# A change to a kernel

A Trainium2 kernel in raw Bass. Each change is traced through the code before it is run; then its result is given, and at the end why.

## The inputs

From the reference program:

~~~python
D_MODEL = 1024
BATCH = 1
SEQ = 128
DEPTH = 2
DEC_BATCH = 1
DEC_SEQ = 512
PAST_LEN = 128
GRID_W = 64
Q_BLOCK = 128
ROPE_THETA = 10000.0
DIFF_HEADS = 4
DIFF_HEAD_DIM = 64
DIFF_V_DIM = 2 * DIFF_HEAD_DIM
DIFF_QK_WIDTH = DIFF_HEADS * 2 * DIFF_HEAD_DIM
DIFF_WIDTH = DIFF_HEADS * DIFF_V_DIM
GQA_HEADS = 8
GQA_KV_HEADS = 2
GQA_HEAD_DIM = 64
GQA_GROUP = GQA_HEADS // GQA_KV_HEADS
GQA_WIDTH = GQA_HEADS * GQA_HEAD_DIM
GQA_KV_WIDTH = GQA_KV_HEADS * GQA_HEAD_DIM
FOURIER_GROUPS = 4
FOURIER_GROUP_DIM = 128
FOURIER_WIDTH = FOURIER_GROUPS * FOURIER_GROUP_DIM
N_BRANCH = 3
BRANCH_WIDTH = 512
IN_SIZES = (DIFF_QK_WIDTH, DIFF_QK_WIDTH, DIFF_WIDTH, GQA_WIDTH, GQA_KV_WIDTH, GQA_KV_WIDTH,
            FOURIER_WIDTH, N_BRANCH * D_MODEL)
IN_COLS = sum(IN_SIZES)
PEER_HEADS = 8
PEER_KEYS = 128
PEER_EXPERTS = PEER_KEYS * PEER_KEYS
PEER_QUERY_DIM = 128
PEER_HALF = PEER_QUERY_DIM // 2
PEER_TOPK = 16
PEER_CHUNK = 128
DEEPNORM_ALPHA = (2 * DEPTH) ** 0.25
def setup_inputs(seed: int = 0) -> dict:
    key = jax.random.key(seed)
    ks = jax.random.split(key, 24)
    def nrm(k, shape, scale):
        return jax.random.normal(k, shape, jnp.float32) * scale
    d = D_MODEL
    return {
        'x_prompt': nrm(ks[0], (BATCH, SEQ, d), 1.0),
        'x_sample': nrm(ks[1], (DEC_BATCH, DEC_SEQ, d), 1.0),
        'cache_diff_k': nrm(ks[2], (DEC_BATCH, DEPTH, PAST_LEN, DIFF_HEADS, 2 * DIFF_HEAD_DIM), 1.0),
        'cache_diff_v': nrm(ks[3], (DEC_BATCH, DEPTH, PAST_LEN, DIFF_HEADS, DIFF_V_DIM), 1.0),
        'cache_gqa_k': nrm(ks[4], (DEC_BATCH, DEPTH, PAST_LEN, GQA_KV_HEADS, GQA_HEAD_DIM), 1.0),
        'cache_gqa_v': nrm(ks[5], (DEC_BATCH, DEPTH, PAST_LEN, GQA_KV_HEADS, GQA_HEAD_DIM), 1.0),
        'c': nrm(ks[6], (DEC_BATCH, d), 1.0),
        'c_ctx': nrm(ks[7], (d,), 1.0),
        'w_mod': nrm(ks[8], (DEPTH, d, 6 * d), 0.5 * d ** -0.5),
        'b_mod': nrm(ks[9], (DEPTH, 6 * d), 0.01),
        'w_in': nrm(ks[10], (DEPTH, d, IN_COLS), d ** -0.5),
        'diff_lam': nrm(ks[11], (DEPTH, 4, DIFF_HEAD_DIM), 0.1),
        'diff_norm_g': 1.0 + nrm(ks[12], (DEPTH, DIFF_V_DIM), 0.01),
        'q_norm_g': 1.0 + nrm(ks[13], (DEPTH, GQA_HEAD_DIM), 0.01),
        'k_norm_g': 1.0 + nrm(ks[14], (DEPTH, GQA_HEAD_DIM), 0.01),
        'w_branch': nrm(ks[15], (DEPTH, N_BRANCH, BRANCH_WIDTH, d), DEEPNORM_BETA * BRANCH_WIDTH ** -0.5),
        'w_out': nrm(ks[16], (DEPTH, d, d), DEEPNORM_BETA * d ** -0.5),
        'ln_g': 1.0 + nrm(ks[17], (DEPTH, 2, d), 0.01),
        'ln_b': nrm(ks[18], (DEPTH, 2, d), 0.01),
        'peer_wq': nrm(ks[19], (DEPTH, d, PEER_HEADS * PEER_QUERY_DIM), d ** -0.5),
        'peer_subkeys': nrm(ks[20], (DEPTH, PEER_HEADS, 2, PEER_KEYS, PEER_HALF), PEER_HALF ** -0.5),
        'peer_u': nrm(ks[21], (DEPTH, PEER_EXPERTS, d), d ** -0.5),
        'peer_v': nrm(ks[22], (DEPTH, PEER_EXPERTS, d), DEEPNORM_BETA),
    }
def setup_inputs(seed=0):
    import zlib
    import numpy as np
    out = dict(_drawn_inputs(seed))
    spreads = {}
    factors = {'cache_diff_k': 7.599,
     'cache_diff_v': 7.265,
     'cache_gqa_k': 8.0,
     'cache_gqa_v': 8.0,
     'b_mod': 3.993,
     'diff_lam': 8.0,
     'diff_norm_g': 8.0,
     'q_norm_g': 8.0,
     'k_norm_g': 5.68}
    for name, (base, spread) in spreads.items():
        noise = np.random.default_rng([zlib.crc32(name.encode()), seed]).standard_normal(out[name].shape)
        drawn = base * np.exp(spread * noise) if base else spread * noise
        out[name] = __import__('jax').numpy.asarray(drawn.astype(out[name].dtype))
    for name, factor in factors.items():
        out[name] = (out[name] * factor).astype(out[name].dtype)
    return out
~~~

## The kernel

This version passes the check below. Parts that the changes do not touch are left out, as marked.

~~~python
from contextlib import ExitStack
from dataclasses import dataclass
import concourse.bass as bass
from concourse import mybir
from concourse.alu_op_type import AluOpType as ALU
F32 = mybir.dt.float32
F32R = mybir.dt.float32r
U32 = mybir.dt.uint32
BF16 = mybir.dt.bfloat16
ACT = mybir.ActivationFunctionType
AX = mybir.AxisListType
P = 128
D = 1024
KC = D // P
LAYERS = 2
NT = 5
T = NT * P
TILES = ((0, 1, 2), (3, 4))
# ... lines 19 to 33 left out
COLUMNS_AFTER = {2: 2, 5: 3, 8: 4, 10: 5}
# ... lines 35 to 55 left out
N_MOD = 24
N_COL = 6
N_HT = 15
N_HTV = 5
N_XT = 20
# ... lines 61 to 71 left out
N_MG = 48
# ... lines 73 to 84 left out
N_QUAD = ND * QUADS
CODE = 32
# ... lines 87 to 93 stand in the diff
assert all((i + 1) * (j + 1) > TOPK or any(a <= i < a + n and j < w for a, n, w in RECTANGLES)
           for i in range(TOPK) for j in range(TOPK))
# ... lines 96 to 98 left out
PER_TURN = 16
# ... lines 100 to 107 stand in the diff
    pairs: object
    whole: object
# ... lines 110 to 124 left out
def layer_at(l, per_layer, n):
    return l * per_layer + n
def trunk(nc, weights, u_rows, v_rows, consts, match_in, x_in, cond, bcol, rows, lnrows, cache_k, cache_v, x_wait,
          y, new_dk, new_dv, new_gk, new_gv, gate_matrix, gate_splits, code_rows):
    ctx = ExitStack()
    with ctx:
        def sem(name):
            return ctx.enter_context(nc.semaphore(name))
        slab_floats = 53200
        slab_at = -(-nc.sbuf_base // 32) * 32
        ctx.enter_context(nc.sbuf_tensor("slab", [P, slab_floats], F32))
        def at(name, shape, offset, dt=F32):
            size = 1
            for s in shape:
                size *= s
            size = size // 2 if dt == BF16 else size
            assert offset + size <= slab_floats, (name, offset, size)
            t = nc.alloc_sbuf_tensor_at(name, [P] + list(shape), dt, offset=slab_at + 4 * offset)
            return t, offset + -(-size // 8) * 8
        o = 0
        const, o = at("const", [NCONST], o)
        row_at = o
        row, o = at("row", [512], o)
        sidx, _ = at("sidx", [NS, P], row_at, U32)
        sgate, _ = at("sgate", [NS, P], row_at + NS * P)
        bc, o = at("bc", [48], o)
        modc, o = at("modc", [48, 2], o)
# ... lines 152 to 154 left out
        mv, o = at("mv", [NT, 2], o)
        var, o = at("var", [64], o)
# ... lines 157 to 163 stand in the diff
        rneg, o = at("rneg", [2], o)
        steps_at = o
        steps, _ = at("steps", [TOPK, TOPK], steps_at, BF16)
# ... lines 167 to 171 left out
        hT, o = at("hT", [KC, T], o)
# ... lines 173 to 176 left out
        ring_lo, _ = at("ring_lo", [RING, SLOT], ring_at, F32R)
        hT_lo, _ = at("hT_lo", [KC, T], ht_at, F32R)
# ... lines 179 to 197 left out
        ckb, _ = at("ckb", [640], ck_at)
        tmp_at = ck_at + 1024
        o = tmp_at
        lamp, _ = at("lamp", [2, 64], tmp_at + 4096)
        xn, _ = at("xn", [NT, D], z_at)
        sq, _ = at("sq", [2560], tmp_at)
        ring_4, _ = at("ring_4", [SLOT], ck_at + SLOT)
        ring_4_lo, _ = at("ring_4_lo", [SLOT], ck_at + SLOT, F32R)
        rot, _ = at("rot", [4, 1024], tmp_at)
        in_hi = [at("in_hi0", [SLOT], f_at, F32R)[0],
                 at("in_hi1", [SLOT], tmp_at + 4224, F32R)[0]]
        acs, _ = at("acs", [2, 2, 512], tmp_at)
# ... lines 210 to 216 left out
        oall, _ = at("oall", [NT, 512], z_at)
        mT, t = of_group("mT", KC, k_at)
        sq_out, _ = at("sq_out", [2560], k_at + KC * COLS[0])
        brT, _ = of_group("brT", 8, q_at)
        diag, _ = at("diag", [2, KC, P], t)
        x_mix = x
# ... lines 223 to 225 left out
        mT_lo, _ = of_group("mT_lo", KC, k_at, F32R)
        brT_hi, _ = of_group("brT_hi", 8, q_at, F32R)
        fT_hi, _ = of_group("fT_hi", 4, f_at, F32R)
# ... lines 229 to 235 stand in the diff
        q2_at = o
        qT2, _ = at("qT2", [8, COLS[1]], o)
# ... lines 238 to 247 left out
        code, _ = at("code", [CODE, P], cand_at, BF16)
# ... lines 249 to 254 left out
        sif16, _ = at("sif16", [16, TOPK, TOPK], score_at, BF16)
        cand16, _ = at("cand16", [16, TOPK, TOPK], cand_at, BF16)
# ... lines 257 to 262 left out
        pif, _ = at("pif", [2, P], o, BF16)
# ... lines 264 to 270 left out
        qT2_a, _ = at("qT2_a", [8, COLS[0]], k_at)
        keys_a, _ = at("keys_a", [HEADS, P], f_at)
        work_a, _ = at("work_a", [16, P], q_at)
# ... lines 274 to 276 left out
        cand16_a, _ = at("cand16_a", [16, TOPK, TOPK], cand_a, BF16)
        small_a = cand_a + SLOT
        assert t <= small_a
        sif16_a, _ = at("sif16_a", [16, TOPK, TOPK], arena, BF16)
# ... lines 281 to 302 left out
        mixed, _ = at("mixed", [ND, D], got_at)
        lnr2, _ = at("lnr2", [2, D], half_at[0])
# ... lines 305 to 327 left out
        PS = ctx.enter_context(nc.psum_tensor("PS", [P, 8 * 512], F32))
        def bank(b, a=0, e=512):
            return PS[:, b * 512 + a:b * 512 + e]
# ... lines 331 to 342 left out
        slot_full = [sem(f"slot_full{i}") for i in range(RING + 1)]
# ... lines 344 to 349 stand in the diff
        kv_stored = sem("kv_stored")
# ... lines 351 to 353 left out
        mod_full = sem("mod_full")
# ... lines 355 to 361 stand in the diff
        row_ready = sem("row_ready")
# ... lines 363 to 365 left out
        xT_full = sem("xT_full")
        hT_ready = sem("hT_ready")
        hT_vector = sem("hT_vector")
# ... lines 369 to 378 left out
        lam_sum = sem("lam_sum")
        lam_exp = sem("lam_exp")
# ... lines 381 to 393 left out
        x_away = sem("x_away")
        x_back = [sem(f"x_back{t}") for t in range(NT)]
# ... lines 396 to 408 left out
        mg_full = sem("mg_full")
# ... lines 410 to 448 left out
        got_used = sem("got_used")
# ... lines 450 to 452 left out
        layer_done = sem("layer_done")
        y_stored = sem("y_stored")
# ... lines 455 to 463 left out
        for g in range(2):
            merges = []
            for n in range(6):
                done = 24 * g + 4 * n
# ... lines 468 to 493 left out
        def _(sp):
# ... lines 495 to 501 left out
            def load_hi(l, g):
                if g < 2:
                    sp.wait_ge(out_full, layer_at(l, N_OUT, out_step(0, g + 3)))
                else:
                    sp.wait_ge(mg_full, layer_at(l, N_MG, 24 + 2 * (g - 1)))
# ... lines 507 to 513 left out
            with sp.Fori(0, LAYERS) as l:
# ... lines 515 to 558 left out
                def store_gates(b0, b1, done):
                    sp.dma_start(gate_matrix.rearrange("b p (g n) -> p b g n", g=2 * ND)[:, b0:b1, 2 * ND - 1, :],
                                 stg[:, 1, b0:b1, :, :].rearrange("p b j t -> p b (j t)")).then_inc(done, 16)
# ... lines 562 to 602 left out
                for s in range(2 * NB - 3, 2 * NB):
# ... lines 604 to 608 left out
                    load(l, PEER + s)
                    if s < 2 * NB - 1:
# ... lines 611 to 633 stand in the diff
                    nc.gpsimd.tensor_tensor(ring_lo[:, p, :], ring[:, p, :], in_hi[k % 2][:, :].bitcast(F32),
                                            ALU.subtract).then_inc(in_lo_ready, 1)
                pool.wait_ge(blk_ready, layer_at(l, N_BLK, 2))
                pool.dma_start(one(new_gk).rearrange("o p n -> (o p) n"), zk[:, 0, :]).then_inc(kv_stored, 16)
                pool.wait_ge(z_ready, layer_at(l, N_Z, 5 * 9))
                pool.dma_start(one(new_dk).rearrange("o p n -> (o p) n"), z[:, 0, 0, :]).then_inc(kv_stored, 16)
                pool.dma_start(one(new_dv).rearrange("o p n -> (o p) n"), V[:, 0, 0:512]).then_inc(kv_stored, 16)
                pool.dma_start(one(new_gv).rearrange("o p n -> (o p) n"), V[:, 0, 512:640]).then_inc(kv_stored, 16)
# ... lines 642 to 648 left out
                pool.wait_ge(row_full, layer_at(l, 2, 2))
                pool.dma_start(lnr[:, :, :], lnrows[l * 2:l * 2 + 1].rearrange("o a n -> (o a n)")
# ... lines 651 to 656 stand in the diff
                    pool.wait_ge(sif_ready, layer_at(l, NT, t + 1))
                    nc.gpsimd.tensor_copy(sif16[:, :, :, :], sif[:, :, :].unsqueeze(3).broadcast_to([P, 16, TOPK, TOPK])
                                          ).then_inc(sif16_ready, 1)
                pool.wait_ge(g_stored[0], layer_at(l, 16 * ND, 16 * ND))
                def gather(phase, k):
# ... lines 662 to 666 left out
                    if n >= GB:
                        pool.wait_ge(got_used, layer_at(l, N_GATHER, n - GB + 1))
                    pool.indirect_dma_start(
                        out=got[n % GB], out_offset=None,
                        in_=u_rows[:, :] if phase % 2 == 0 else v_rows[:, :],
                        in_offset=bass.IndirectOffsetOnAxis(ap=sidx[:, phase // 2, k:k + 1], axis=0),
                    ).then_inc(got_full[n % GB], 16)
                for phase in range(PHASES):
                    if phase % 2 == 0:
# ... lines 676 to 682 stand in the diff
            pool.wait_ge(kv_stored, 64 * LAYERS)
        @block.tensor
        def _(pe):
            mm = nc.tensor.matmul
            def group(out, pairs):
                for n, (a, b) in enumerate(pairs):
                    last = mm(out, a, b, start=(n == 0), stop=(n == len(pairs) - 1))
                return last
            def turn(out, in_):
                return nc.tensor.transpose(out, in_, ident)
            def mod_product(slot_w, out):
                w = slot_w.rearrange("p (k n) -> p k n", k=KC)
                for c in range(KC):
# ... lines 696 to 708 stand in the diff
                    mm(out, a_hi, b_lo, start=False, stop=False)
                    return mm(out, a_lo, b_hi, start=False, stop=final)
# ... lines 711 to 728 stand in the diff
                        for h in range(2):
                            j = 10 * part + 2 * t + h
                            if part == 0 and t >= 2:
                                if h == 0:
                                    pe.wait_ge(hT_ready, layer_at(l, N_HT, t - 1))
                                else:
                                    pe.wait_ge(hT_vector, layer_at(l, N_HTV, t - 1))
                            for c in range(4):
# ... lines 737 to 746 stand in the diff
                                pe.wait_ge(modc_ready, layer_at(l, 4, n // 4))
                            modulation(MOD2_SLOT[n], bank(6 + n % 4 // 2, 256 * (n % 2), 256 * (n % 2) + 256))
                def project(k, turns=()):
# ... lines 750 to 752 left out
                    for t in range(NT):
# ... lines 754 to 758 left out
                        for c in range(KC):
# ... lines 760 to 765 stand in the diff
                            pe.wait_ge(blk_ready, layer_at(l, N_BLK, 2))
                            pe.wait_ge(params, layer_at(l, 16 * PARAM_DMAS, 16 * PARAM_DMAS))
# ... lines 768 to 808 left out
                def dft_channels(k):
# ... lines 810 to 813 left out
                    if k == 0:
                        pe.wait_ge(modc_ready, layer_at(l, 4, 4))
# ... lines 816 to 846 left out
                def turn_probs(g, m):
                    t, u = unit(g)
                    src = wd[:, g // 2 % 2, :] if u < 4 else prob[:, 1, m, :]
# ... lines 850 to 852 left out
                    if t == 0:
                        turn(bank(6, 0, P), src[:, 0:P]).then_inc(t_full, 1)
# ... lines 855 to 916 left out
                def merge(group, j):
# ... lines 918 to 933 left out
                    elif group and j < 6:
                        pe.wait_ge(mg_done, layer_at(l, N_MG, 24 + j - 3))
                    elif j >= 2:
                        pe.wait_ge(mg_done, layer_at(l, N_MG, 24 * group + j - 1))
# ... lines 938 to 944 left out
                    src = fT[group] if n == 2 else brT[group][:, 4 * n:4 * n + 4, :]
                    group_sum(y_part, wb[:, :, dc * P:dc * P + P], src).then_inc(mg_full, 1)
                def group_sum(out, a, b):
                    return group(out, [(a[:, c, :], b[:, c, :]) for c in range(4)])
                def project_out(grp):
                    pe.wait_ge(mg_done, layer_at(l, N_MG, 24 * grp + 23))
                    tiles = TILES[grp]
# ... lines 952 to 1015 left out
                for j in range(24):
                    merge(1, j)
                    if j == 3:
# ... lines 1019 to 1022 left out
                        pe.wait_ge(mg_done, layer_at(l, N_MG, 24 + 4))
# ... lines 1024 to 1144 left out
        def _(act):
            A = nc.scalar.activation
# ... lines 1147 to 1161 stand in the diff
                    A(std[:, n0:n], var[:, n0:n], ACT.Sqrt).then_inc(std_ready, 1)
                def modulate(part, tiles):
                    for t in tiles:
                        s = 0 if t == 0 else 1
                        for h in range(1 if part == 0 else 2):
                            j = 10 * part + 2 * t + h
                            act.wait_ge(xT_full, layer_at(l, N_XT, j + 1))
                            b = ln_bank(part, t, h)
                            for c in range(4):
                                k = 4 * h + c
                                q = 24 * part + k
                                last = A(hT[:, k, t * P:t * P + P], bank(b, c * P, c * P + P), ACT.Identity,
                                         bias=modc[:, q, s:s + 1], scale=modc[:, q + 8, s:s + 1])
                            last.then_inc(hT_ready, 1)
                def in_slot_hi(k):
                    if k < N_IN:
# ... lines 1178 to 1201 stand in the diff
                            qk_out(*args)
                        j = 5 * k + t
                        act.wait_ge(z_full, layer_at(l, N_Z, j + 1))
                        src = bank(j % 4, 0, 256)
                        if k < 2:
                            dst = z[:, 0, t, :].rearrange("p (c v d) -> p c v d", c=4, v=2)[:, :, k, :]
                            last = nc.scalar.copy(dst, src.rearrange("p (c d) -> p c d", c=4))
                        elif k == 2:
                            nc.scalar.copy(zk[:, t, :], src[:, 0:P])
                            last = nc.scalar.copy(V[:, t, 512:640], src[:, P:256])
                        else:
                            n = (k - 3) // 2
                            cols = slice(256 * ((k - 3) % 2), 256 * ((k - 3) % 2) + 256)
# ... lines 1215 to 1222 left out
                def qk_out(dst, n, scale=1.0):
                    j = tr[0]
                    act.wait_ge(tr_full, layer_at(l, N_TR, j + 1))
                    src = bank(4 + j % 2, 0, n * P)
                    if dst.ndim == 3:
                        src = src.rearrange("p (c n) -> p c n", c=n)
                    if scale == 1.0:
                        nc.scalar.copy(dst, src).then_inc(tr_ready, 1)
                    else:
                        nc.scalar.mul(dst, src, scale).then_inc(tr_ready, 1)
# ... lines 1233 to 1245 left out
                def dft_out1(k):
                    act.wait_ge(f1_full, layer_at(l, N_F, k + 1))
                    if k == 0:
                        nc.scalar.copy(acs[:, 0, :, :].rearrange("p a n -> p (a n)"), PS[:, 2048:3072]).then_inc(f1_ready, 1)
# ... lines 1250 to 1253 left out
                def dft_out2(k):
                    act.wait_ge(f2_full, layer_at(l, N_F, k + 1))
                    src = bank(6 + k % 2)
                    if k == 0:
                        nc.scalar.copy(fT[0][:, :, 0:P], src.rearrange("p (g n) -> p g n", g=4)).then_inc(f2_ready, 1)
                    else:
                        nc.scalar.copy(fT[0][:, k - 1, P:P + 1], src[:, 0:1])
                        nc.scalar.copy(fT[1][:, k - 1, 0:1], src[:, WAVES - 1:WAVES])
                        nc.scalar.copy(acs[:, k % 2, 1, 0:512 - WAVES], src[:, WAVES:512]).then_inc(f2_edges, 1)
# ... lines 1263 to 1313 left out
                def merged_hi(group, c):
                    act.wait_ge(mg_done, layer_at(l, N_MG, 24 * group + 16 + c + 1))
                    nc.scalar.copy(mT_hi[group][c], mT[group][:, c, :]).then_inc(mT_hi_ready, 1)
                def rows_out(w):
                    act.wait_ge(row_full, layer_at(l, 2, w + 1))
                    nc.scalar.copy((gate1, gate2)[w][:, :, :].rearrange("p s n -> p (s n)"),
                                   PS[:, 2048:4096]).then_inc(row_ready, 1)
                def sigmoids(group, j):
                    act.wait_ge(mg_full, layer_at(l, N_MG, 24 * group + j + 1))
                    if j >= 2:
                        act.wait_ge(mg_done, layer_at(l, N_MG, 24 * group + j - 1))
                    A(sg[:, j % 2, 0:COLS[group]], merge_banks(group, j)[1], ACT.Sigmoid).then_inc(sg_ready, 1)
                    if j % 2 and (group == 0 or j >= 21):
                        slot_hi(group, j // 2 + 2)
# ... lines 1328 to 1335 stand in the diff
                        slot_hi(group, g)
# ... lines 1337 to 1343 left out
                def expand_indices(t, b):
                    act.wait_ge(sif_ready, l * NT + t + 1)
                    nc.scalar.copy(b.sif16[:, :, :, :], b.sif[:, :, :].unsqueeze(3).broadcast_to([P, 16, TOPK, TOPK])
                                   ).then_inc(sif16_ready, 1)
                def exp_best(t, b):
                    act.wait_ge(best_ready, l * NT + t + 1)
                    A(b.pw[:, :, :], b.pv[:, :, :], ACT.Exp).then_inc(exp_ready, 1)
# ... lines 1351 to 1372 left out
                act.wait_ge(mod_ready, layer_at(l, 2, 2))
# ... lines 1374 to 1397 left out
                def late_out(j, k, b, cols):
                    act.wait_ge(q_full, layer_at(l, N_Q, j))
                    nc.scalar.copy(qT2[:, 2 * k:2 * k + 2, cols],
                                   bank(b).rearrange("p (h n) -> p h n", h=2)[:, :, cols]).then_inc(q_ready, 1)
# ... lines 1402 to 1439 left out
                for t in range(ND):
                    if t == ND - 1:
                        split_hi(0, 0)
                    for n in range(QUADS + 1):
# ... lines 1444 to 1451 left out
                        if t == 1 and n == 24:
                            act.wait_ge(sc_full, layer_at(l, NT, NT))
                            nc.scalar.copy(hT_hi[:, :, :], hT[:, :, D0:T]).then_inc(hhi_ready, 1)
# ... lines 1455 to 1459 left out
                def gelu(b, buf_wait=True):
                    for j in range(2):
# ... lines 1462 to 1464 left out
                        A(act_g[:, j, :], bank(j, 0, TD), ACT.Gelu).then_inc(gelu_ready, 1)
# ... lines 1466 to 1470 left out
                def picked_gelu(s):
                    act.wait_ge(picked_ready, layer_at(l, NS, s + 1))
                    A(weight[:, :], picked[:, :], ACT.Gelu).then_inc(picked_act, 1)
# ... lines 1474 to 1500 left out
        def _(dve):
            tt, ts_, copy = nc.vector.tensor_tensor, nc.vector.tensor_scalar, nc.vector.tensor_copy
            stt = nc.vector.scalar_tensor_tensor
            reduce = nc.vector.tensor_reduce
            nc.vector.memset(cnds[:, :, :], 0.0).then_inc(cond_clear, 1)
            for _ in range(2):
# ... lines 1507 to 1519 stand in the diff
                    for t in tiles:
                        for h in range(2):
                            nc.vector.bn_stats(stats[:, t, h, :], src[:, t, 512 * h:512 * h + 512])
                    aggregate(tiles if all_of is None else all_of)
                def aggregate(tiles=range(NT)):
                    a, e = tiles[0], tiles[-1] + 1
                    dve.drain()
                    for t in tiles:
                        nc.vector.bn_aggr(mv[:, t, :], stats[:, t, :, :].rearrange("p a b -> p (a b)"))
                    dve.drain()
                    ts_(var[:, a:e], mv[:, a:e, 1], EPS, None, ALU.add).then_inc(var_ready, 1)
                def inverse_root(k, tiles=range(NT)):
                    a, e = tiles[0], tiles[-1] + 1
# ... lines 1533 to 1535 left out
                def h_low(t):
                    ts = slice(t * P, t * P + P)
                    dve.wait_ge(h_hi_ready, layer_at(l, NT, t + 1))
# ... lines 1539 to 1555 stand in the diff
                dve.drain()
                reduce(lamw[:, 0:2], lamp[:, :, :], AX.X, ALU.add).then_inc(lam_sum, 1)
                dve.wait_ge(lam_exp, l + 1)
                tt(lamw[:, 4:5], lamw[:, 2:3], lamw[:, 3:4], ALU.subtract)
                copy(lamw[:, 6:7], const[:, bass.ds(l * 2 + (C_LAM + 1), 1)])
                dve.drain()
# ... lines 1562 to 1585 stand in the diff
                    c = ropec.unsqueeze(2).broadcast_to([P, 4, heads, 32])
                    s = ropes.unsqueeze(2).broadcast_to([P, 4, heads, 32])
# ... lines 1588 to 1592 left out
                    dve.drain()
                    tt(xe, r[0], r[1], ALU.subtract)
# ... lines 1595 to 1607 stand in the diff
                    tmp = sq[:, 0:64 * n].rearrange("p (n d) -> p n d", d=64)
                    tt(tmp, v, v, ALU.mult)
                    dve.drain()
                    reduce(var[:, n0:n0 + n], tmp, AX.X, ALU.add)
                    dve.drain()
                ts_(var[:, 0:50], var[:, 0:50], 1.0 / 64, EPS, ALU.mult, ALU.add).then_inc(var_ready, 1)
# ... lines 1614 to 1616 left out
                for v, n0, n, g0 in ((gq, 0, 40, 256), (gk, 40, 10, 320)):
                    tt(v, v, rstd[:, n0:n0 + n].unsqueeze(2).broadcast_to([P, n, 64]), ALU.mult)
# ... lines 1619 to 1624 left out
                for buf, done in ((1, 25), (0, 35)):
# ... lines 1626 to 1628 left out
                    dve.wait_ge(z_ready, layer_at(l, N_Z, done))
# ... lines 1630 to 1632 left out
                def waves_out(k):
# ... lines 1634 to 1636 left out
                    tt(fT[1][:, k - 1, 1:2 * P], even[:, ::-1], odd[:, ::-1], ALU.add).then_inc(f2_ready, 1)
# ... lines 1638 to 1644 left out
                def maxima(g):
# ... lines 1646 to 1649 left out
                    reduce(nbias[:, g % 2, :], s, AX.X, ALU.min).then_inc(mx_ready, 1)
                def weights_of(g):
# ... lines 1652 to 1656 left out
                    if g % 2:
                        for m in range(2):
                            ts_(prob[:, 1, m, 0:w], prob[:, 1, m, 0:w], rinv[:, q, m:m + 1], None, ALU.mult).then_inc(w_ready, 1)
# ... lines 1660 to 1665 left out
                    stt(wd[:, b, 0:w], prob[:, 0, 1, 0:w], rneg[:, b:b + 1], prob[:, 0, 0, 0:w],
                        ALU.mult, ALU.add).then_inc(w_ready, 1)
# ... lines 1668 to 1690 left out
                ts_(modc[:, 32:40, :], modc[:, 32:40, :], 1.0, None, ALU.add).then_inc(mod_ready, 1)
# ... lines 1692 to 1703 left out
                def gated(group, j):
                    size = COLS[group]
                    dve.wait_ge(sg_ready, layer_at(l, N_MG, 24 * group + j + 1))
# ... lines 1707 to 1711 left out
                    else:
                        tt(mtmp[:, 0:size], y_part, s, ALU.mult)
                        dve.drain()
                        tt(m, m, mtmp[:, 0:size], ALU.add).then_inc(mg_done, 1)
# ... lines 1716 to 1720 left out
                def mixed_in(group, j):
                    tiles = TILES[group]
                    k, t = j // len(tiles), tiles[0] + j % len(tiles)
                    s = 0 if t == 0 else 1
                    cols = slice(256 * k, 256 * k + 256)
                    if k == 0:
                        dve.wait_ge(x_back[t], 16 * (l + 1))
# ... lines 1728 to 1730 left out
                    stt(x_mix[:, t, cols], x_mix[:, t, cols], ALPHA, otmp[:, j % 2, :], ALU.mult, ALU.add).then_inc(out_done, 1)
# ... lines 1732 to 1750 left out
                ts_(var[:, 0:20], var[:, 0:20], 1.0 / P, EPS, ALU.mult, ALU.add).then_inc(var_ready, 1)
# ... lines 1752 to 1883 left out
                def listed(t):
# ... lines 1885 to 1887 left out
                    tt(sidx[:, t, :], idx_a[:, 0, :], idx_a[:, 1, :], ALU.add).then_inc(sidx_ready, 1)
# ... lines 1889 to 1985 left out
                tt(hT_lo[:, :, D0:T], hT[:, :, D0:T], hT_hi[:, :, :].bitcast(F32), ALU.subtract).then_inc(hlo_ready, 1)
# ... lines 1987 to 1991 left out
                def weigh(b, u, turn):
                    dve.drain()
                    dve.wait_ge(g_loaded[u], 16 * (l * (NB // 2) + turn + 1))
# ... lines 1995 to 2001 left out
                def rows_of(phase, turn, c):
# ... lines 2003 to 2005 left out
                    dve.wait_ge(got_full[c % GB], 16 * (l * (N_GATHER // GB) + turn * (PER_TURN // GB) + (c // GB + 1)))
                    b3 = got[c % GB].rearrange("p (c n) -> p c n", c=KC)
                    if phase % 2 == 0:
                        hs = hT[:, :, s * P:s * P + P]
                        stt(b3, b3, 1.0, hs, ALU.mult, ALU.mult,
                            accum_out=pick16[:, c:c + 1]).then_inc(got_used, 1)
                    else:
                        stt(sums[c % 4], b3, weight16[:, c:c + 1], sums[c % 4], ALU.mult, ALU.add).then_inc(got_used, 1)
# ... lines 2014 to 2058 left out
                for phase in range(PHASES):
# ... lines 2060 to 2071 left out
                    else:
                        if phase == PHASES - 1:
                            dve.wait_ge(v_full, layer_at(l, NB, NB - 1))
                            nc.vector.memset(lamw[:, 10:11], 0.0).then_inc(ring_free, 1)
                        mix_row(phase // 2)
                dve.wait_ge(v_full, layer_at(l, NB, NB))
                nc.vector.memset(lamw[:, 12:13], 0.0).then_inc(ring_free, 1)
# ... lines 2079 to 2083 left out
                for t in range(ND):
                    stt(x[:, NS + t, :], x[:, NS + t, :], ALPHA, mixed[:, t, :], ALU.mult, ALU.add)
                dve.drain()
                for t in range(NS, NT):
                    for h in range(2):
                        nc.vector.bn_stats(stats[:, t, h, :], x[:, t, 512 * h:512 * h + 512])
# ... lines 2090 to 2098 stand in the diff
    ang = 2 * np.pi * ((n[:, None] * n[None, :]) % P) / P
    cos, sin = np.cos(ang) / np.sqrt(f(P)), np.sin(ang) / np.sqrt(f(P))
    tok = np.arange(4 * P)
    freq = np.float32(10000.0) ** (-np.arange(16, dtype=np.float32) / np.float32(16))
    pos = np.concatenate([(tok // 64)[:, None] * freq, (tok % 64)[:, None] * freq], -1).astype(np.float32)
    rc = np.cos(pos.astype(f)).reshape(4, P, 32).transpose(1, 0, 2).reshape(P, P)
    rs = np.sin(pos.astype(f)).reshape(4, P, 32).transpose(1, 0, 2).reshape(P, P)
    lam = []
    for layer in range(LAYERS):
# ... lines 2108 to 2116 stand in the diff
    ang = 2 * np.pi * ((m[:, None] * m[None, :]) % (4 * P)) / (4 * P)
    waves = np.concatenate([np.cos(ang[:, 0:WAVES]), np.sin(ang[:, 1:WAVES - 1])], 1) / np.sqrt(f(4 * P))
    dft = waves.astype(np.float32).reshape(4, P, 4 * P).transpose(1, 0, 2).reshape(P, SLOT)
    bit = (n[:, None] >> np.arange(7)) & 1
    value = 2.0 * (2 * bit - 1) * 0.5 ** np.arange(7)
    own = 1.0 - 2 * bit.sum(1)
    match = np.zeros((4, CODE, 2, 4, P), np.float32)
# ... lines 2124 to 2145 left out
        for group in range(2):
# ... lines 2147 to 2167 left out
def build(nc):
# ... lines 2169 to 2179 left out
    x_wait = dram("x_wait", (LAYERS, NT, P, D), "Internal")
    gate_splits = dram("gate_splits", (2 * N_SPLITS, P, SLOT), "Internal")
    code_rows = dram("code_rows", (P // 4, P, P // 2), "Internal")
    trunk(nc, **ins, **outs, gate_matrix=gate_matrix, x_wait=x_wait, gate_splits=gate_splits, code_rows=code_rows)
def layouts(np, i):
    c = np.ascontiguousarray
    table, dft, match = constants(np)
    rows = np.concatenate([i["diff_lam"].reshape(LAYERS, 256), i["q_norm_g"], i["k_norm_g"], i["diff_norm_g"]], 1)
# ... lines 2188 to 2217 left out
~~~

## The check

Each version is built for the chip and then run in the instruction-level simulator with its race detector on. The run must end, and the outputs must be finite and agree with the reference within bounds. A version can fail by a data race, a semaphore race, a deadlock, NaN or inf, wrong values, a read of memory that it has not written, or a refusal by the build. The simulator fills memory that was never written with NaN and refuses most reads of bytes that still belong to an earlier tile.

## Change 1, to the kernel above

~~~diff
--- before.py
+++ after.py
@@ -87,7 +87,7 @@
 CODE_AT = (2, 1, 3)
 BEST_AFTER = (17, 17)
 N_SPLIT = 2 * NB
-PARAM_DMAS = 4
+PARAM_DMAS = 3
 EXPERTS = KEYS * KEYS
 RECTANGLES = ((0, 1, 16), (1, 2, 8), (3, 4, 4), (7, 9, 2))
 PAIRS = sum(n * w for _, n, w in RECTANGLES)
@@ -100,8 +100,8 @@
 TURNS = P // PER_TURN
 N_GATHER = PHASES * P
 EARLY = 8
-C_ID, C_IOTA, C_COS, C_SIN, C_NSIN, C_ROPEC, C_ROPES, C_ONE, C_LAM, C_BASE, C_SEL = 0, 128, 256, 384, 512, 640, 768, 896, 1024, 1028, 1030
-NCONST = 1032
+C_ID, C_IOTA, C_COS, C_SIN, C_NSIN, C_ROPEC, C_ROPES, C_ONE, C_LAM, C_BASE = 0, 128, 256, 384, 512, 640, 768, 896, 1024, 1028
+NCONST = 1030
 @dataclass
 class Picked:
     work: object
@@ -157,7 +157,6 @@
         std, o = at("std", [64], o)
         rstd, o = at("rstd", [64], o)
         lamw, o = at("lamw", [16], o)
-        modp, o = at("modp", [16, 2], o)
         nbias, o = at("nbias", [2, 2], o)
         rsum, o = at("rsum", [2, 2], o)
         rinv, o = at("rinv", [4, 2], o)
@@ -229,7 +228,7 @@
         mT_hi = [[h[g][:, c, :] for h in (brT_hi, fT_hi) for c in range(4)] for g in range(2)]
         gate1, _ = at("gate1", [2, D], tmp_at + 3840)
         mrow, _ = at("mrow", [1024], slab_floats - 1024)
-        mrow_first, _ = at("mrow_first", [1024], slab_floats - 1024)
+        mrow_first = [mrow, at("mrow_first1", [1024], tmp_at)[0]]
         o = arena
         stg, o = at("stg", [2, NB, 2, 64], o)
         xn2, _ = at("xn2", [ND, D], arena)
@@ -344,6 +343,7 @@
         setup = sem("setup")
         ring_free = sem("ring_free")
         layer_free = sem("layer_free")
+        bc_in = sem("bc_in")
         params = sem("params")
         ln1_rows = sem("ln1_rows")
         ln2_rows = sem("ln2_rows")
@@ -355,7 +355,6 @@
         mrow_ready = sem("mrow_ready")
         col_full = sem("col_full")
         mod_ready = sem("mod_ready")
-        col_kept = sem("col_kept")
         modc_ready = sem("modc_ready")
         diag_ready = sem("diag_ready")
         row_full = sem("row_full")
@@ -611,23 +610,28 @@
                         b = s - (2 * NB - 3) + NB - 2
                         sp.wait_ge(weighed, layer_at(l, NB, b - 1))
                         load_g(b, b % 2)
-            sp.wait_ge(layer_done, LAYERS)
-            sp.dma_start(y.rearrange("t p d -> p t d"), x[:, :, :]).then_inc(y_stored, 16)
-            sp.wait_ge(y_stored, 16)
+            for t in range(NT):
+                sp.wait_ge(layer_done, t + 1)
+                sp.dma_start(y[t], x[:, t, :]).then_inc(y_stored, 16)
+            sp.wait_ge(y_stored, 16 * NT)
         @block.gpsimd
         def _(pool):
             pool.dma_start(cnd[:, :, :], cond.rearrange("p (k s) -> p k s", s=2)).then_inc(cond_in, 16)
-            pool.dma_start(x[:, :, :], x_in.rearrange("t p d -> p t d")).then_inc(setup, 16)
+            for t in range(NT):
+                pool.dma_start(x[:, t, :], x_in[t]).then_inc(x_away, 16)
             pool.dma_start(const[:, :], consts).then_inc(setup, 16)
             for l in range(LAYERS):
                 def one(ap):
                     return ap[l:l + 1]
-                pool.wait_ge(layer_free, l + 1)
-                pool.dma_start(bc[:, :], one(bcol).rearrange("o p n -> (o p) n")).then_inc(params, 16)
+                pool.dma_start(bc[:, :], one(bcol).rearrange("o p n -> (o p) n")).then_inc(bc_in, 16)
+                if l:
+                    pool.wait_ge(got_used, N_GATHER * l)
                 pool.dma_start(row[:, :], one(rows).rearrange("o n -> (o n)").partition_broadcast(P)).then_inc(params, 16)
                 pool.dma_start(ckb[:, :], one(cache_k).rearrange("o p n -> (o p) n")).then_inc(params, 16)
                 pool.dma_start(V[:, 5, :], one(cache_v).rearrange("o p n -> (o p) n")).then_inc(params, 16)
-                pool.dma_start(one(x_wait).rearrange("o t p d -> p (o t) d"), x[:, :, :]).then_inc(x_away, 16)
+                for t in range(NT if l else 0):
+                    pool.wait_ge(layer_free, NT * (l - 1) + t + 1)
+                    pool.dma_start(x_wait[l, t], x[:, t, :]).then_inc(x_away, 16)
                 for k in range(N_IN):
                     p = POSITION[IN_SLOT[k]]
                     pool.wait_ge(in_hi_ready, layer_at(l, N_IN, k + 1))
@@ -651,6 +655,10 @@
                                .partition_broadcast(P)).then_inc(ln1_rows, 16)
                 for g in range(10, 12):
                     slot_lo(g)
+                for group in range(2):
+                    pool.wait_ge(mg_full, layer_at(l, N_MG, 24 * group + 24))
+                    for t in TILES[group]:
+                        pool.dma_start(x_mix[:, t, :], x_wait[l, t] if l else x_in[t]).then_inc(x_back[t], 16)
                 pool.wait_ge(out_full, layer_at(l, N_OUT, N_OUT))
                 pool.dma_start(match[:, :, :].rearrange("p a k -> p (a k)").bitcast(F32), match_in).then_inc(table_full, 16)
                 for t in range(NS + 1, NT):
@@ -676,7 +684,6 @@
                         pool.wait_ge(sidx_ready, layer_at(l, NS, phase // 2 + 1))
                     for k in range(P):
                         gather(phase, k)
-                pool.wait_ge(setup, 32)
                 pool.wait_ge(v_full, layer_at(l, NB, NB))
                 pool.dma_start(lnr2[:, :, :], lnrows[l * 2 + 1:l * 2 + 2].rearrange("o a n -> (o a n)")
                                .partition_broadcast(P)).then_inc(ln2_rows, 16)
@@ -696,13 +703,8 @@
                     g = c % 4
                     last = mm(out[32 * g:32 * g + 32, :], cnds[:, c, :], w[:, c, :], start=(c < 4), stop=(c >= 4))
                 last.then_inc(mod_full, 1)
-            def selected_columns(n, src, out):
-                pe.wait_ge(mrow_ready, n)
-                for k in range(8):
-                    last = mm(out[:, 2 * k:2 * k + 2], src[:, k * P:k * P + P], const[:, C_SEL:C_SEL + 2],
-                              start=True, stop=True)
-                last.then_inc(col_full, 1)
             pe.wait_ge(cond_ready, 1)
+            pe.wait_ge(setup, 16)
             with pe.Fori(0, LAYERS) as l:
                 def three(out, a_hi, a_lo, b_hi, b_lo, first, final):
                     mm(out, a_hi, b_hi, start=first, stop=False)
@@ -711,18 +713,17 @@
                 def modulation(slot, out):
                     wait_slot(pe, l, slot)
                     mod_product(slot_at(slot), out)
-                def mod_columns(n):
+                def mod_columns(n, rows, b):
                     pe.wait_ge(mrow_ready, n)
                     for k in range(8):
-                        last = turn(bank(6 + k // 4, k % 4 * P, k % 4 * P + P), mrow[:, k * P:k * P + P])
+                        last = turn(bank(b + k // 4, k % 4 * P, k % 4 * P + P), rows[:, k * P:k * P + P])
                     last.then_inc(col_full, 1)
                 for k in range(FIRST_MODS):
                     if k == 4:
                         pe.wait_ge(acc_taken, l + 1)
                     modulation(k, PS[:, 256 * k:256 * k + 256])
-                for n in range(2):
-                    selected_columns(layer_at(l, N_COL, n + 1), mrow_first, bank(0, 16 * n, 16 * n + 16))
-                pe.wait_ge(col_kept, l + 1)
+                    if k in (5, 7):
+                        mod_columns(layer_at(l, N_COL, k // 7 + 1), mrow_first[k // 7], 2 * (k // 7))
                 def ln_turn(part, src, tiles, first=0):
                     for t in tiles:
                         pe.wait_ge(xn_ready, layer_at(l, 10, 5 * part + t + 1))
@@ -737,10 +738,10 @@
                                 last = turn(bank(ln_bank(part, t, h), c * P, c * P + P),
                                             src[:, t - first, (4 * h + c) * P:(4 * h + c + 1) * P])
                             last.then_inc(xT_full, 1)
-                ln_turn(0, xn, range(NT))
+                ln_turn(0, xn, range(3))
                 def modulations(k):
                     if k in COLUMNS_AFTER:
-                        mod_columns(layer_at(l, N_COL, COLUMNS_AFTER[k] + 1))
+                        mod_columns(layer_at(l, N_COL, COLUMNS_AFTER[k] + 1), mrow, 6)
                     for n in range(16):
                         if IN_SLOT[k] < MOD2_SLOT[n] <= IN_SLOT[k] + MODS_AFTER[k]:
                             if n % 4 == 0 and n:
@@ -760,6 +761,8 @@
                             last = three(bank(j % 4, 0, 256), of_tile(h_hi, t)[:, c, :], hT_lo[:, c, t * P:t * P + P],
                                          w_hi[:, c, :], w_lo[:, c, :], c == 0, c == KC - 1)
                         last.then_inc(z_full, 1)
+                        if k == 0 and t < 2:
+                            ln_turn(0, xn, [t + 3])
                         if turns and t == 0:
                             pe.wait_ge(blk_ready, layer_at(l, N_BLK, {5: 1, 7: 3, 9: 4}[k]))
                         if turns and k == 5 and t == 3:
@@ -1147,15 +1150,11 @@
             act.wait_ge(cond_in, 16)
             act.wait_ge(cond_clear, 1)
             A(cnds[:, :, 0:2], cnd[:, :, :], ACT.Silu).then_inc(cond_ready, 1)
-            act.wait_ge(setup, 32)
             def mod_rows(slots, n, dst, src):
                 act.wait_ge(mod_full, slots)
                 if n is not None:
                     act.wait_ge(col_full, n)
                 nc.scalar.copy(dst, src).then_inc(mrow_ready, 1)
-            def keep_columns(n, b):
-                act.wait_ge(col_full, n)
-                nc.scalar.copy(modp[:, :, :].rearrange("p q s -> p (q s)"), bank(b, 0, 32)).then_inc(col_kept, 1)
             with act.Fori(0, LAYERS) as l:
                 def root(k, n, n0=0):
                     act.wait_ge(var_ready, layer_at(l, N_STD, k + 1))
@@ -1178,24 +1177,23 @@
                         wait_slot(act, l, IN_SLOT[k])
                         nc.scalar.copy(in_hi[k % 2][:, :], ring[:, POSITION[IN_SLOT[k]], :]).then_inc(in_hi_ready, 1)
                 act.wait_ge(acc_taken, l + 1)
-                mod_rows(layer_at(l, N_MOD, 4), None, mrow_first[:, :], PS[:, 0:1024])
+                for n in range(2):
+                    mod_rows(layer_at(l, N_MOD, 4 * n + 4), None, mrow_first[n][:, :], PS[:, 1024 * n:1024 * n + 1024])
                 root(0, NT)
-                mod_rows(layer_at(l, N_MOD, 8), layer_at(l, N_COL, 1), mrow_first[:, :], PS[:, 1024:2048])
-                keep_columns(layer_at(l, N_COL, 2), 0)
                 in_slot_hi(0)
-                act.wait_ge(lam_sum, l + 1)
-                A(lamw[:, 2:4], lamw[:, 0:2], ACT.Exp).then_inc(lam_exp, 1)
                 act.wait_ge(mod_ready, layer_at(l, 2, 1))
                 for t in range(NT):
                     modulate(0, [t])
                     act.drain()
                     if t == 0:
-                        act.wait_ge(x_away, 16 * (l + 1))
+                        act.wait_ge(x_away, layer_at(l, 16 * NT, 16 * NT))
                         act.wait_ge(xn_ready, layer_at(l, 10, NT))
                     act.wait_ge(hT_vector, layer_at(l, N_HTV, t + 1))
                     nc.scalar.copy(of_tile(h_hi, t), hT[:, :, t * P:t * P + P]).then_inc(h_hi_ready, 1)
                     if t == 2:
                         in_slot_hi(1)
+                act.wait_ge(lam_sum, l + 1)
+                A(lamw[:, 2:4], lamw[:, 0:2], ACT.Exp).then_inc(lam_exp, 1)
                 def project(k, turns=()):
                     for t in range(NT):
                         for args in turns[t] if turns else ():
@@ -1328,8 +1326,6 @@
                     if j >= 17:
                         merged_hi(group, j - 17)
                 def restore(group):
-                    for t in TILES[group]:
-                        act.dma_start(x_mix[:, t, :], x_wait[bass.ds(l, 1), t].rearrange("o p d -> p (o d)")).then_inc(x_back[t], 16)
                     merged_hi(group, 7)
                     for g in (14, 15):
                         act.wait_ge(out_full, layer_at(l, N_OUT, out_step(group, g - 13)))
@@ -1507,13 +1503,12 @@
                 nc.vector.memset(lamw[:, 10:11], 0.0).then_inc(ring_free, 1)
                 dve.drain()
             nc.vector.memset(lamw[:, 10:11], 0.0).then_inc(acc_taken, 1)
-            dve.wait_ge(setup, 32)
+            dve.wait_ge(setup, 16)
             for j in range(7):
                 nc.vector.memset(masks[:, j:j + 1], 1 << j)
             copy(steps[:, :, :], iota[:, 0:TOPK].unsqueeze(2).broadcast_to([P, TOPK, TOPK]))
-            copy(lamw[:, 8:10], const[:, 0:2]).then_inc(layer_free, 1)
-            dve.drain()
-            with dve.Fori(0, LAYERS) as l:
+            dve.wait_ge(x_away, 16 * NT)
+            for l in range(LAYERS):
                 def root_wait(k):
                     dve.wait_ge(std_ready, layer_at(l, N_STD, k + 1))
                 def statistics(src, tiles=range(NT), all_of=None):
@@ -1539,17 +1534,47 @@
                     tt(hT_lo[:, :, ts], hT[:, :, ts], of_tile(h_hi, t).bitcast(F32), ALU.subtract).then_inc(h_lo_ready, 1)
                 def normalise(t, dst):
                     return ts_(dst, x[:, t, :], mv[:, t, 0:1], rstd[:, t:t + 1], ALU.subtract, ALU.mult)
-                def post_norm(src, rows_sb, tiles):
+                def post_norm(src, rows_sb, tiles, done=None):
                     for t in tiles:
                         stt(x[:, t, :], src[:, t, :], mv[:, t, 0:1], rows_sb[:, 0, :], ALU.subtract, ALU.mult)
                     dve.drain()
                     for t in tiles:
                         last = stt(x[:, t, :], x[:, t, :], rstd[:, t:t + 1], rows_sb[:, 1, :], ALU.mult, ALU.add)
-                    return last
+                        if done is not None:
+                            last.then_inc(done, 1)
+                def mod_add(n):
+                    dve.wait_ge(col_full, layer_at(l, N_COL, n + 1))
+                    at_bank = 2 * n if n < 2 else 6
+                    parts = PS[:, 512 * at_bank:512 * at_bank + 1024].rearrange("p (q g r) -> p q r g", q=8, g=4)[:, :, 0:2, :]
+                    cols, more = modc[:, 8 * n:8 * n + 8, :], bc[:, 8 * n:8 * n + 8].unsqueeze(2).broadcast_to([P, 8, 2])
+                    reduce(cols, parts, AX.X, ALU.add)
+                    dve.drain()
+                    if n == 1:
+                        stt(cols, cols, 1.0, more, ALU.add, ALU.add).then_inc(mod_ready, 1)
+                    else:
+                        last = tt(cols, cols, more, ALU.add)
+                        if n:
+                            last.then_inc(modc_ready, 1)
                 statistics(x)
                 inverse_root(0)
                 for t in range(NT):
                     normalise(t, xn[:, t, :]).then_inc(xn_ready, 1)
+                dve.wait_ge(bc_in, 16 * (l + 1))
+                for n in range(2):
+                    mod_add(n)
+                dve.drain()
+                for t in range(NT):
+                    dve.wait_ge(xT_full, layer_at(l, N_XT, 2 * t + 2))
+                    for c in range(4):
+                        k = 4 + c
+                        s = 0 if t == 0 else 1
+                        last = ts_(hT[:, k, t * P:t * P + P], bank(4 + (2 * t + 1) % 4, c * P, c * P + P),
+                                   modc[:, k + 8, s:s + 1], modc[:, k, s:s + 1], ALU.mult, ALU.add)
+                    last.then_inc(hT_vector, 1)
+                    dve.drain()
+                    if t:
+                        h_low(t - 1)
+                h_low(NT - 1)
                 dve.wait_ge(params, layer_at(l, 16 * PARAM_DMAS, 16 * PARAM_DMAS))
                 lv = row[:, 0:256].rearrange("p (a b d) -> p a b d", a=2, b=2)
                 tt(lamp[:, :, :], lv[:, :, 0, :], lv[:, :, 1, :], ALU.mult)
@@ -1562,24 +1587,6 @@
                 tt(lamw[:, 4:5], lamw[:, 4:5], const[:, bass.ds(l * 2 + C_LAM, 1)], ALU.add)
                 dve.drain()
                 ts_(lamw[:, 5:6], lamw[:, 4:5], -1.0, None, ALU.mult)
-                dve.wait_ge(col_kept, l + 1)
-                cols = modp
-                tt(modc[:, 0:8, :], cols[:, 0:8, :], bc[:, 0:8].unsqueeze(2).broadcast_to([P, 8, 2]), ALU.add)
-                stt(modc[:, 8:16, :], cols[:, 8:16, :], 1.0, bc[:, 8:16].unsqueeze(2).broadcast_to([P, 8, 2]),
-                    ALU.add, ALU.add).then_inc(mod_ready, 1)
-                dve.drain()
-                for t in range(NT):
-                    dve.wait_ge(xT_full, layer_at(l, N_XT, 2 * t + 2))
-                    for c in range(4):
-                        k = 4 + c
-                        s = 0 if t == 0 else 1
-                        last = ts_(hT[:, k, t * P:t * P + P], bank(4 + (2 * t + 1) % 4, c * P, c * P + P),
-                                   modc[:, k + 8, s:s + 1], modc[:, k, s:s + 1], ALU.mult, ALU.add)
-                    last.then_inc(hT_vector, 1)
-                    dve.drain()
-                    if t:
-                        h_low(t - 1)
-                h_low(NT - 1)
                 def rotary(v, heads):
                     e = v.rearrange("p t h (f two) -> p t h f two", two=2)
                     xe, xo = e[:, :, :, :, 0], e[:, :, :, :, 1]
@@ -1595,13 +1602,6 @@
                     return tt(xo, r[2], r[3], ALU.add)
                 gq = z[:, 0, :, :].rearrange("p t (h d) -> p (t h) d", d=64)
                 gk = zk[:, :, :].rearrange("p t (h d) -> p (t h) d", d=64)
-                def mod_add(n):
-                    dve.wait_ge(col_full, layer_at(l, N_COL, n + 1))
-                    parts = PS[:, 3072:4096].rearrange("p (q g r) -> p q r g", q=8, g=4)[:, :, 0:2, :]
-                    reduce(modc[:, 8 * n:8 * n + 8, :], parts, AX.X, ALU.add)
-                    dve.drain()
-                    tt(modc[:, 8 * n:8 * n + 8, :], modc[:, 8 * n:8 * n + 8, :],
-                       bc[:, 8 * n:8 * n + 8].unsqueeze(2).broadcast_to([P, 8, 2]), ALU.add).then_inc(modc_ready, 1)
                 dve.wait_ge(z_ready, layer_at(l, N_Z, 15))
                 mod_add(2)
                 for v, n0, n in ((gq, 0, 40), (gk, 40, 10)):
@@ -2090,9 +2090,8 @@
                 aggregate()
                 inverse_root(13)
                 dve.wait_ge(ln2_rows, 16 * (l + 1))
-                post_norm(x, lnr2, range(NT)).then_inc(layer_done, 1)
+                post_norm(x, lnr2, range(NT), layer_done if l == LAYERS - 1 else layer_free)
                 dve.drain()
-                copy(lamw[:, 8:10], const[:, 0:2]).then_inc(layer_free, 1)
 def constants(np):
     f = np.float64
     n = np.arange(P)
@@ -2108,9 +2107,8 @@
         init = 0.8 - 0.6 * np.exp(-0.3 * layer)
         lam += [init, 1.0 - init]
     base = [layer * EXPERTS for layer in range(LAYERS)]
-    sel = np.eye(32)[:, 0:2]
     parts = [np.eye(P), np.tile(n, (P, 1)), cos, sin, -sin, rc, rs, np.ones((P, P)), np.tile(lam, (P, 1)),
-             np.tile(base, (P, 1)), np.tile(sel, (4, 1))]
+             np.tile(base, (P, 1))]
     table = np.concatenate(parts, 1).astype(np.float32)
     assert table.shape[1] == NCONST
     m = np.arange(4 * P)
~~~

### Trace

1. Hunks in order.
- `PARAM_DMAS` becomes 3. `C_SEL` goes and `NCONST` becomes 1030. `modp` goes. `mrow_first` becomes a pair, the second at `tmp_at`.
- Semaphore `bc_in` is added and `col_kept` removed.
- SP: y is stored per tile on `layer_done`.
- Pool: x is loaded per tile on `x_away`, bc goes on `bc_in`, a `got_used` wait precedes `row`, `x_wait` is written per tile in layer 1 only, the restore DMAs move here from ACT, and the `setup` wait goes.
- PE: `selected_columns` is replaced by `mod_columns` in banks 0-3, and `ln_turn` of tiles 3 and 4 moves into `project(0)`.
- ACT: two `mod_rows`, no `keep_columns`, lambda Exp later, restore DMAs gone.
- DVE: Python loop, `mod_add` for n = 0 and 1, lambda work later, `post_norm` increments per tile.
- `constants`: `sel` goes.

2. Table width. Seven 128-wide tables and the ones table make 1024, lam adds 4 and base adds 2: 1030 = `NCONST`. `at` rounds to 8, so `const` still takes 1032. Dropping `modp` moves later buffers down by 32 floats, which stays 32-byte aligned and needs no space sum.

3. First modulation. With 8 products of 256 columns, k = 0..3 fill banks 0-1 and k = 4..7 fill banks 2-3. After k = 5, `k // 7` is 0: PE waits `mrow_ready` 1, set by the ACT copy of PS[0:1024] after `mod_full` 4, then transposes into banks 0-1. After k = 7 it waits 2 and writes banks 2-3, which ACT has finished reading. ACT needs `mod_full` 8 for the second copy, and PE needs only `mrow_ready` 1 to get there. No cycle.

4. DVE reads. `mod_add(0)` waits `col_full` 6l+1 and reads banks 0-1 while PE may write bank 3; `mod_add(1)` waits 6l+2 and reads banks 2-3. Does a later PE write to banks 0-3 overtake this? `project(0)` needs h tile 0, whose `h_lo_ready` DVE gives only after both reductions. `ln_turn` uses banks 4-7. No conflict.

5. Is the layout summed correctly? Row 32g+r of the product becomes column 32g+r of each transpose; `(q g r)` with r in 0:2, reduced over g, gives [P, 8, 2]. The n = 1 branch adds 1.0, as the scale needs. `mod_ready` rises only at n = 1, yet the modc[0:8] add precedes a drain inside `mod_add(1)`, so it has landed. `modc_ready` rises for n = 2..5, four per layer, matching `layer_at(l, 4, 4)`.

6. `bc` in layer 1 is overwritten without `layer_free`. Pool has just passed `v_full` NB. PE passed `modc_ready` 4 of that layer long before, so all DVE reads of `bc` are finished. `bc_in` is 16 and 32 exactly.

7. `mrow_first1` occupies tmp_at..tmp_at+1024. `ring_4` starts at ck_at+2048 = tmp_at+1024; `ckb` ends at ck_at+640; `lamp` is at tmp_at+4096. None overlaps. `sq`, `rot` and `acs` share the bytes, but their visible uses come after `z_ready`, hence after `col_full` 2. At layer 1 ACT writes there after `acc_taken` l+1, possibly while DVE still reads `mixed` and `lnr2`. Whether those lie over tmp_at depends on `got_at` and `half_at`, which are left out.

8. Layer 1 parameters. `row` covers `sidx` and `sgate`. `pool.wait_ge(got_used, N_GATHER * l)` follows every gather and every DVE `rows_of`; the weights come before those. `ckb` and V[:, 5] now arrive before the layer ends, beside reads of `mixed` and `lnr2`; again the offsets are left out. Three DMAs times 16 gives 48 per layer on `params`.

9. x traffic. Layer 0: five loads give `x_away` 80; DVE waits 80, ACT waits `layer_at(0, 80, 80)` = 80. Layer 1: `layer_free` reaches 1..5 from `post_norm`, pool writes `x_wait[1, t]`, giving 160, and ACT waits 160 before `h_hi` replaces x. Only full totals are awaited, so the shared DMA semaphore is sound (the Trainium skill, DMA: Bandwidth & Descriptors, asks for full counts). Layer 0 never writes `x_wait[0]` and never reads it: the restore reads `x_in[t]`.

10. Restore moved to Pool. Group 0 waits `mg_full` 24, group 1 waits 48; PE completes matmuls in order, so group reads of h are over. Could DVE starve? `mixed_in(0)` needs `x_back[0]`; pool has only slots 10 and 11 and the lnr load before it, and the load schedule suggests these feed the first group's merges, though `slot_lo` is left out. PE's merges of group 1 need nothing later from pool. The old issue point had waited for `mg_done` 23 only, so DVE's gate 23 could already run beside it; the new one adds overlap with gate 22 of the same kind.

11. Interleaved transposes, layer 0. PE does tiles 0, 1, 2; tile 2 waits `hT_ready` 1 and `hT_vector` 1. `project(0)` t = 0 needs `h_low(0)`, issued by DVE in its t = 1 pass. `ln_turn` 3 needs `hT_ready` 2 and `hT_vector` 2 for banks 6-7, met. t = 1 needs `h_low(1)`, from DVE's t = 2 pass. `ln_turn` 4 needs 3 and 3. t = 2 needs `h_low(2)`, after `xT_full` 8, already sent. t = 3 needs `h_low(3)` after `xT_full` 10, also sent. No cycle.

12. Does `z`, which shares `z_at` with `xn`, get written before tile 4 is transposed? ACT stores z only after its modulate loop, which waited `hT_vector` 5, hence `xT_full` 10. Ordered.

13. Lambda. ACT waits `lam_sum` after the loop; DVE sends it after `h_low(4)`, which needs `h_hi_ready` 5 from that loop. PE at t = 4 needs bank 0 freed by ACT, and DVE's lambda work needs nothing from PE there. Closed.

14. Removed `setup` waits. PE waits 16 itself before using `ident`. ACT reaches its later work through DVE's `var_ready`, after DVE's `setup` 16. Pool's only printed setup wait was redundant. Hidden waits for 32 or on `layer_free` cannot be seen.

15. Output. The last layer's second `stt` per tile raises `layer_done` to 1..5, and SP stores y[t] after t+1, then waits 80. `post_norm` now returns None; its other call is left out. With integer l, `bass.ds(l * 2 + C_LAM, 1)` is a fixed slice, and `layer_at` gives plain counts.

16. Weighing. No printed line gives a fault. The riskiest new accesses are the layer 1 writes to `mrow_first1`, `ckb` and V[:, 5] beside the tail of layer 0. `acc_taken` and `got_used` close the printed part, and only unseen offsets could spoil it, as a data race. The forecast is a pass, with a race as the main alternative.

Verdict before the run: it passes the check (chance of passing: 72 in 100).

### Result

The version passed the check. It also gave the right result on a Trainium2 chip.

## Why change 1 passed

A near version failed with a data race:

~~~text
RaceCondition: Single-core race (core 0)
WRITE(row_50) without proper synchronization with prior op READ(sidx_51) that updates got_full4 to 1024, but this WRITE only waited on got_full4 >= 1008. The current op is SDMA packets on SWDGE queue 0 (qPoolDynamic) engines 0,1,2,3,4,5,6,7,8,9,10,11,12,13,14,15 (#532 on engine 0).
Prior Instruction I-3472 :  PL DMACopy out=[dt.float32@got_b_171_set:[[4096, 128], [1, 1024]]] in=[dt.float32@v_rows_set:[[1024, 32768], [1, 1024]], dt.uint32@sidx_51_set+252:[[256, 128], [1, 1]], R[Pool_last_index_3470]] queue=qPoolDynamic mode=Copy oob_is_err=True cce_op=AluOpType.bypass single_packet=False ant_dge_precooked=False  update:S[got_full4]+=16
[cut]
~~~

From that version to this one:

~~~diff
--- before.py
+++ after.py
@@ -618,5 +618,6 @@
         def _(pool):
             pool.dma_start(cnd[:, :, :], cond.rearrange("p (k s) -> p k s", s=2)).then_inc(cond_in, 16)
-            pool.dma_start(x[:, :, :], x_in.rearrange("t p d -> p t d")).then_inc(x_away, 16 * NT)
+            for t in range(NT):
+                pool.dma_start(x[:, t, :], x_in[t]).then_inc(x_away, 16)
             pool.dma_start(const[:, :], consts).then_inc(setup, 16)
             for l in range(LAYERS):
@@ -624,4 +625,6 @@
                     return ap[l:l + 1]
                 pool.dma_start(bc[:, :], one(bcol).rearrange("o p n -> (o p) n")).then_inc(bc_in, 16)
+                if l:
+                    pool.wait_ge(got_used, N_GATHER * l)
                 pool.dma_start(row[:, :], one(rows).rearrange("o n -> (o n)").partition_broadcast(P)).then_inc(params, 16)
                 pool.dma_start(ckb[:, :], one(cache_k).rearrange("o p n -> (o p) n")).then_inc(params, 16)
~~~

The place most easily broken is the layer 1 reload of `row`. `sidx` and `sgate` are placed at `row_at`, inside those bytes, and each gather reads its indices from `sidx`. Change 1 drops Pool's wait on `layer_free` there. What remains just before it, `v_full`, counts PE's work and does not cover the last gathers.

The near version lacked `pool.wait_ge(got_used, N_GATHER * l)`. Its message names the pair: the write of `row_50` against the read of `sidx_51` by I-3472, a gather from `v_rows` into `got_b`. That gather takes `got_full4` to 1024, its 64th increment of 16, while the write had waited only for 1008, the 63rd. Pool's own buffer wait covers only the gather that last used a buffer, so that wait does not cover the last gather into each buffer.

The added wait closes this. DVE's `rows_of` waits for the full `got_full` count before the `stt` that raises `got_used`, so `N_GATHER` in layer 1 means that every layer 0 gather has landed and has read its indices. The rule is in the DMA skill page: only the full completion count orders a later DMA across the engines over which the packets are spread, and issue on the same queue does not. For this pair the message asks for the full count: 1024, where the write had waited only for 1008.

In the kernel before the change, `pool.wait_ge(layer_free, l + 1)` protected `row`.

The trace in hindsight. The forecast was right. Step 8 decided it: it placed `sidx` and `sgate` under `row` and closed the reload with `got_used` after every gather, which is the pair in the near version's message.

Several closures rested on left-out lines. Steps 7 and 8 left open whether `mrow_first1`, `ckb` and V[:, 5] lie over `mixed` or `lnr2`; step 10 guessed at `slot_lo`; step 14 left hidden `setup` waits open; step 15 left the other `post_norm` call open. Step 16 leans on `acc_taken`, whose increment inside the loop is not printed. The passing run reported no race, hang or failure at these places in the simulator; the right result on the chip is a separate observation. Step 8 gave `got_used` less weight than the unseen offsets, though the near run shows that this wait is what prevents a race.

To carry over. When a wait for the end of a layer is replaced by finer ones, check each reload whose bytes alias a gather's index list: its issuing engine must wait on something that implies full completion of the last gather into every buffer, since issue order on the same queue does not give that across the DMA engines.
